# A change to a kernel

A Trainium2 kernel in Tile. Each change is traced through the code before it is run; then its result is given, and at the end why.

## The inputs

From the reference program:

~~~python
D_MODEL = 1024
BATCH = 1
SEQ = 1024
DEPTH = 1
RWKV_WIDTH = D_MODEL // 2
RWKV_HEAD = 64
RWKV_HEADS = RWKV_WIDTH // RWKV_HEAD
DECAY_RANK = 64
AAA_RANK = 64
GATE_RANK = 128
RWKV_SPLITS = (RWKV_WIDTH, 2 * RWKV_WIDTH, 3 * RWKV_WIDTH,
               3 * RWKV_WIDTH + DECAY_RANK, 3 * RWKV_WIDTH + DECAY_RANK + AAA_RANK)
N_RWKV_COLS = 3 * RWKV_WIDTH + DECAY_RANK + AAA_RANK + GATE_RANK
LNX_EPS = 64e-5
S5_WIDTH = D_MODEL // 2
S5_GROUP = 16
S5_GROUPS = S5_WIDTH // S5_GROUP
S5_STATE = 64
STEP_MIN = 1e-3
STEP_MAX = 1e-1
N_IN_COLS = N_RWKV_COLS + S5_WIDTH + 2 * D_MODEL
D_FF = 256 * ((8 * D_MODEL // 3 + 255) // 256)
CONV_WIDTH = 3
NORM_EPS = 1e-6
kernel_name = 'hybrid_rwkv7_s5_gated_merge_convffn'
~~~

The reference program's inputs, by name, type and shape:

~~~text
x: float32 [1, 1024, 1024]
norm_mix_pre: float32 [1, 1024]
norm_mix_post: float32 [1, 1024]
norm_ffn_pre: float32 [1, 1024]
norm_ffn_post: float32 [1, 1024]
w_in: float32 [1, 1024, 4352]
b_gate: float32 [1, 2048]
rwkv_shift_mu: float32 [1, 1792]
rwkv_w0: float32 [1, 512]
rwkv_w2: float32 [1, 64, 512]
rwkv_a0: float32 [1, 512]
rwkv_a2: float32 [1, 64, 512]
rwkv_g2: float32 [1, 128, 512]
rwkv_k_k: float32 [1, 512]
rwkv_k_a: float32 [1, 512]
rwkv_r_k: float32 [1, 8, 64]
rwkv_lnx_w: float32 [1, 512]
rwkv_lnx_b: float32 [1, 512]
s5_a_re: float32 [1, 32, 64]
s5_a_im: float32 [1, 32, 64]
s5_b_re: float32 [1, 32, 64, 16]
s5_b_im: float32 [1, 32, 64, 16]
s5_c_re: float32 [1, 32, 16, 64]
s5_c_im: float32 [1, 32, 16, 64]
s5_d: float32 [1, 512]
s5_log_step: float32 [1, 32]
s5_w_glu: float32 [1, 512, 512]
s5_b_glu: float32 [1, 512]
w_branch_rwkv: float32 [1, 512, 1024]
w_branch_s5: float32 [1, 512, 1024]
w_out: float32 [1, 1024, 1024]
ffn_w_up: float32 [1, 1024, 5632]
ffn_conv_w: float32 [1, 3, 5632]
ffn_conv_b: float32 [1, 5632]
ffn_w_down: float32 [1, 2816, 1024]
~~~

## The kernel

This version passes the check below. Parts that the changes do not touch are left out, as marked.

~~~python
import math
from contextlib import ExitStack
import numpy as np
import concourse.bass as bass
import concourse.tile as tile
from concourse import mybir
F32 = mybir.dt.float32
F32R = mybir.dt.float32r
I32 = mybir.dt.int32
AF = mybir.ActivationFunctionType
ALU = mybir.AluOpType
AX = mybir.AxisListType
# ... lines 13 to 25 left out
VEC = {}
# ... lines 27 to 34 left out
CST = {}
# ... lines 36 to 41 left out
def _constants():
    c = np.zeros((128, NCST), np.float32)
    def put(name, a):
        o, n = CST[name]
        c[:, o:o + n] = a
    p = np.arange(128)
    put("ident", np.eye(128))
    s, t = (p % 64)[:, None], (p % 64)[None, :]
    g = np.where(p[None, :] < 64, s < t, s <= t)
    put("gmask", np.concatenate([g, g[:, 0:64]], axis=1))
    put("ones_bd", (p[:, None] // 64) == (p[None, :] // 64))
    put("nrow", np.broadcast_to(p[None, :], (128, 128)))
    x = np.zeros((128, 8, 32))
    for lane in range(128):
        for i in range(8):
            x[lane, i, 4 * i + lane // 32] = 1
    put("xinit", x.reshape(128, 256))
    put("smask", np.broadcast_to((np.arange(512) % 64 != 0)[None, :], (128, 512)))
    return c
class Kern:
    def __init__(self, tc, a, out, dbg=None):
        self.tc, self.nc, self.a, self.out = tc, tc.nc, a, out
        self.dbg = dbg or {}
        self.n = 0
        tc.cur_priority += 1000000
    def dump(self, name, ap):
        if name in self.dbg:
            self.nc.sync.dma_start(self.dbg[name], ap)
    def nm(self, s):
        self.n += 1
        return f"{s}_{self.n}"
    def t4(self, shape):
        return self.s5p.tile(list(shape), F32, tag="T4", name=self.nm("t4"), bufs=NT4)
    def t2(self, dt=F32, shape=(128, 512)):
        return self.work.tile(list(shape), dt, tag="T2", name=self.nm("t2"))
    def ev(self, shape=(128, 512)):
        return self.evp.tile(list(shape), F32, tag="ev", name=self.nm("ev"))
    def mmp(self):
        return self.ps.tile([128, 1024], F32, tag="mm", name=self.nm("mm"), bufs=2)
    def gmp(self):
        if self.tail:
            self.flip = not self.flip
            return self.mmp()[:, 0:512] if self.flip else self.chp()
        return self.ps.tile([128, 512], F32, tag="gm", name=self.nm("gm"), bufs=self.ngm)
    def rp(self, shape=(128, 512)):
        return self.ps.tile(list(shape), F32, tag="rp", name=self.nm("rp"), bufs=2)
    def chp(self, par=None):
        tag = "ch" if par is None else f"ch{par}"
        return self.ps.tile([128, 512], F32, tag=tag, name=self.nm("ch"), bufs=2)
    def chk(self, bufs=2):
        return self.psx.tile([128, 1024], F32, tag="chk", name=self.nm("chk"), bufs=bufs)
    def chb(self):
        return self.psx.tile([128, 512], F32, tag="chb", name=self.nm("chb"), bufs=2)
    def vec(self, name, i):
        o, _ = VEC[name]
        return self.vecs[:, o + i:o + i + 1]
    def cst(self, name):
        o, n = CST[name]
        return self.csts[:, o:o + n]
    def rsqrt(self, x, n, tag):
        nc = self.nc
        V = nc.vector
        y = self.small.tile([128, n], F32, tag=tag + "y", name=self.nm("rsy"), bufs=2)
        h = self.small.tile([128, n], F32, tag=tag + "h", name=self.nm("rsh"), bufs=2)
        yi = y.bitcast(I32)
        V.tensor_scalar(yi, x.bitcast(I32), 1, None, ALU.logical_shift_right)
        V.tensor_scalar(yi, yi, -1.0, float(0x5F3759DF), ALU.mult, ALU.add)
        for _ in range(3):
            V.tensor_tensor(h, y, y, ALU.mult)
            V.scalar_tensor_tensor(h, h, -0.5, x, ALU.mult, ALU.mult)
            V.scalar_tensor_tensor(y, h, 1.5, y, ALU.add, ALU.mult)
        return y
    def load_w(self, *srcs):
        nc = self.nc
        wh, wl = [], []
        with self.tc.high_priority(HPW):
            for src in srcs:
                for o in range(0, src.shape[1], 512):
                    n = min(512, src.shape[1] - o)
                    h = self.wp.tile([128, 512], F32R, tag="wh", name=self.nm("wh"), bufs=NWH)
# ... lines 122 to 128 stand in the diff
        return wh, wl
    def mm3_steps(self, ps, w, wk, xh, xl, ks=None, first=True, last=True):
        wh, wl = w
        ks = list(ks or range(len(xh)))
        for k in ks:
            j = wk + k
            a0, z0 = first and k == ks[0], last and k == ks[-1]
            self.open += a0 - z0
            o = slice(j % 4 * 128, j % 4 * 128 + 128)
            a, b = wh[j // 4][:, o], wl[j // 4][:, o]
            mm = self.nc.tensor.matmul
            mm(ps, a, xh[k], start=a0, stop=False)
            mm(ps, a, xl[k], start=False, stop=False)
            mm(ps, b, xh[k], start=False, stop=z0)
            yield 0.68
    def skewed(self, tiles, xs, ks, late):
        xh, xl = [x[0] for x in xs], [x[1] for x in xs]
        ps = [self.gmp() for _ in tiles]
        ks = list(ks)
        for p, (w, _) in zip(ps, tiles):
            yield from self.mm3_steps(p, w, 0, xh, xl, ks[:-late], last=False)
        for p, (w, use) in zip(ps, tiles):
            yield from self.mm3_steps(p, w, 0, xh, xl, ks[-late:], first=False)
            use(p)
    def mm3(self, *args):
        for _ in self.mm3_steps(*args):
            pass
    def drive(self, lanes):
        lanes = [[prio, gen, 0.0] for prio, gen in lanes]
        while lanes:
            for lane in lanes:
                prio, gen, ready = lane
                if self.fill and not self.pause and self.credit < 0:
                    continue
                if ready() if callable(ready) else ready <= self.now:
                    with self.tc.high_priority(prio):
                        r = next(gen, None)
                    if r is None:
                        lanes.remove(lane)
                    else:
                        self.now += r[0]
                        self.credit -= PACE * r[0] * (r[2] if len(r) > 2 else 1)
                        lane[2] = r[1] if callable(r[1]) else self.now + r[1]
                    break
            else:
                if not self.background():
                    t = [x[2] for x in lanes if not callable(x[2])]
                    assert t, "no lane can run"
                    self.now = min(t)
    def background(self):
        while self.fill and not self.pause:
            with self.tc.high_priority(self.fill_prio):
                c = next(self.fill[0], None)
            if c is not None:
                self.now += c
                self.credit = min(self.credit + c, CREDIT)
                return True
            self.fill.pop(0)
        return False
    def drain(self, done=None):
        while not (done and done()) and self.background():
            pass
    def split(self, hi, lo, x, eng=None):
        self.nc.scalar.copy(hi, x)
        (eng or self.nc.vector).tensor_tensor(lo, x, hi.bitcast(F32), ALU.subtract)
    def split_half(self, hi, lo, x, eng=None):
        self.nc.scalar.mul(hi, x, 0.5)
        self.nc.vector.scalar_tensor_tensor(lo, x, 0.5, hi.bitcast(F32), ALU.mult, ALU.subtract)
    def hsplit(self, x, k, hp, half=False, eng=None):
        hi = hp.tile([128, 512], F32R, tag=f"hh{k}", name=self.nm("hh"), bufs=1)
        lo = hp.tile([128, 512], F32R, tag=f"hl{k}", name=self.nm("hl"), bufs=1)
        (self.split_half if half else self.split)(hi, lo, x, eng or self.nc.vector)
        return hi, lo
    def sumsq(self, ss, sq, first):
        for tb in range(4):
            self.nc.tensor.matmul(ss[:, tb:tb + 1], sq[:, tb * 128:(tb + 1) * 128], self.ones1,
                                  start=first and tb == 0, stop=True, skip_group_check=True)
    def tm(self):
        return self.nrt.tile([128, 512], F32, tag="Tm", name=self.nm("tm"), bufs=NTM)
    def tx(self):
# ... lines 209 to 249 left out
    def s5_setup(self):
# ... lines 251 to 254 left out
        with self.tc.tile_pool(reuse_waits="tile", name="s5tmp", bufs=1) as pool:
# ... lines 256 to 279 left out
            def exp_parts(x):
# ... lines 281 to 290 left out
                for kk in (k1, k2):
                    i = sm(dt=I32)
                    V.tensor_scalar(i, kk, 127.0, 2.0 ** 23, ALU.add, ALU.mult)
                    out.append(i.bitcast(F32))
# ... lines 295 to 404 left out
    def s5_load(self, b):
        g8 = slice(b * 8, b * 8 + 8)
        self.s5w[b] = []
        for n, j in (("s5_b", 0), ("s5_b", 1), ("s5_c", 0), ("s5_c", 1)):
            t = self.s5c.tile([128, 8, 16], F32, tag=f"{n}{j}", name=self.nm(n), bufs=2)
            self.nc.sync.dma_start(t, self.a[n][j, :, g8, :])
            self.s5w[b].append(t)
    def s5_tables(self, b, d):
# ... lines 413 to 420 left out
            return self.s5p.tile([128, 8, 16], F32, tag="sml", bufs=6, name=self.nm("sml"))
# ... lines 422 to 436 left out
        ca = self.s5p.tile([128, 8, 9, 16], F32, tag="ca", name=self.nm("ca"), bufs=2)
        ct = self.s5p.tile([128, 8, 9, 16], F32, tag="ct", name=self.nm("ct"))
        cb = self.s5p.tile([128, 8, 9, 16], F32, tag="cb", name=self.nm("cb"), bufs=2)
# ... lines 440 to 445 left out
        ct2 = self.s5p.tile([128, 8, 9, 16], F32, tag="ct", name=self.nm("ct"))
# ... lines 447 to 451 left out
        ps = self.chk().rearrange("p (g n) -> p g n", n=128)
        for g in range(8):
            nc.tensor.transpose(ps[:, g], w[:, g], self.cst("ident"))
        A.copy(wT[:, :, 0:2, :], ps.rearrange("p g (a n) -> p g a n", n=64))
        A.mul(wT[:, :, 2, :], ps[:, :, 0:64], -1.0)
        yield 1.0, 0
        kpad = self.s5p.tile([16, 8, 15, 16], F32, tag="kpad", name=self.nm("kpad"))
        G.memset(kpad[:, :, 0:7, :], 0.0)
        ps = self.chk().rearrange("p (g n) -> p g n", n=128)
        for g in range(8):
            mm(ps[0:16, g], bb[:, g, :], ca[:, g, 0:8, :], start=g % 4 == 0, stop=True, skip_group_check=True)
        A.copy(kpad[:, :, 7:15, :], ps[0:16].rearrange("p g (j c) -> p g j c", c=16))
        dg = self.s5p.tile([16, 8, 16], F32, tag="dg", name=self.nm("dg"))
        o, _ = CST["ident"]
# ... lines 466 to 473 left out
        def bc_n(x):
            return x[:, g8].unsqueeze(2).to_broadcast([128, 8, 128])
        V.tensor_tensor(ph, nrow, bc_n(s["fh"]), ALU.mult)
        V.tensor_scalar(cs, ph, MAGIC, -MAGIC, ALU.add, ALU.add)
        V.tensor_tensor(ph, ph, cs, ALU.subtract)
        V.tensor_tensor(sn, nrow, bc_n(s["fl"]), ALU.mult)
        V.tensor_tensor(ph, ph, sn, ALU.add)
        V.tensor_scalar(cs, ph, MAGIC, -MAGIC, ALU.add, ALU.add)
        V.tensor_tensor(ph, ph, cs, ALU.subtract)
        A.activation(cs, ph, AF.Abs)
        A.activation(sn, ph, AF.Sin, scale=SIN_SCALE)
        A.activation(cs, cs, AF.Sin, bias=self.hpi, scale=-SIN_SCALE)
        d.update(ca=ca, cb=cb, cs=cs, sn=sn, toep=toep, wT=wT)
        yield 1.8, T_TRIG
    def s5_batch(self, b, d, ys):
        nc, V, G, A = self.nc, self.nc.vector, self.nc.gpsimd, self.nc.scalar
        s = self.s5
        mm = nc.tensor.matmul
        ca, cb, cs, sn, toep, wT = (d[n] for n in ("ca", "cb", "cs", "sn", "toep", "wT"))
        u8 = self.u8[b]
        z = self.t4(shape=(128, 8, 128))
        G.memset(z[:, :, 0:1], 0.0)
        rot = self.t4(shape=(128, 8, 128))
        yield 0, T_US
        p1, p2 = (self.chk().rearrange("p (g n) -> p g n", n=128) for _ in range(2))
        for p, o in ((p1, 0), (p2, 1)):
            for g in range(8):
                mm(p[:, g], wT[:, g, o:o + 2, :], u8[:, g, :], start=g % 4 == 0, stop=True, skip_group_check=True)
        r2 = self.t4(shape=(128, 8, 128))
        V.tensor_tensor(rot, p1, cs, ALU.mult)
        V.tensor_tensor(r2, p2, sn, ALU.mult)
        V.tensor_tensor(rot, rot, r2, ALU.add)
        for g in range(8):
            gg = b * 8 + g
            V.tensor_tensor_scan(z[:, g, 1:128], s["rho"][:, gg:gg + 1].to_broadcast([128, 127]),
                                 rot[:, g, 0:127], 0.0, ALU.mult, ALU.add)
        V.tensor_tensor(rot, z, sn, ALU.mult)
        V.tensor_tensor(z, z, cs, ALU.mult)
        y8 = self.t4(shape=(128, 8, 128))
        yield 3.6, T_SCAN
        ps = self.chk().rearrange("p (g n) -> p g n", n=128)
        for g in range(8):
            mm(ps[:, g], toep[:, g], u8[:, g, :], start=g % 4 == 0, stop=False, skip_group_check=True)
            mm(ps[:, g], ca[:, g, 1:9, :], z[:, g, :], start=False, stop=False, skip_group_check=True)
            mm(ps[:, g], cb[:, g, 1:9, :], rot[:, g, :], start=False, stop=True, skip_group_check=True)
        A.copy(y8, ps)
        for th in range(2):
            A.dma_start(ys[th].rearrange("c g j n -> j c g n"), y8[:, :, th * 64:th * 64 + 64])
        yield 5.4, 0
    def rwkv_setup(self):
        nc = self.nc
        self.S = [self.rk.tile([128, 2, 64], F32, name=f"S{g}") for g in range(2)]
        for g in range(2):
            nc.gpsimd.memset(self.S[g], 0.0)
    def tg(self, tag, bufs, shape=(128, 512), dt=F32, pool=None):
        return (pool or self.rk).tile(list(shape), dt, tag=tag, name=self.nm(tag), bufs=bufs)
    def rwkv_tiles(self, d, g, th):
        d.update(g=g, th=th)
        pool = self.rk if g else self.rka
        d["ar"] = self.tg("ar", 1, (128, 2, 8, 128), pool=pool)
        d["bk"] = self.tg("bk", 1, (128, 2, 8, 128), pool=self.rka)
        d["gr"] = self.tg("gr", 1, (128, 2, 8, 2, 128), pool=pool)
        d["v"] = {}
        d["pt"] = self.tg("pt", 2, (128, 8, 2))
        d["md"] = self.dram.tile([2, 2, 16, 32, 32], F32, tag="md", name=self.nm("md"), bufs=3)
        d["bv"] = self.dram.tile([2, 128, 512], F32, tag="bv", name=self.nm("bv"), bufs=3)
    def rwkv_front(self, d, u):
        nc, V, G, A = self.nc, self.nc.vector, self.nc.gpsimd, self.nc.scalar
        mm = nc.tensor.matmul
        o = slice(d["th"] * 512, d["th"] * 512 + 512)
        p = 2 * d["g"] + u
        ar, bk = d["ar"][:, u], d["bk"][:, u]
        ar0, ar1, bk0, bk1 = [[x[HS[h], :, HS[h ^ j]] for h in range(2)] for x in (ar, bk) for j in range(2)]
        gf = d["gr"][:, u].rearrange("p c h t -> p (c h t)")
        kk, yb, pe = gf[:, 0:512], gf[:, 512:1024], gf[:, 1024:1544].rearrange("p (c t) -> p c t", t=65)
        def c64(x):
            return x.rearrange("p (c t) -> p c t", t=64)
        def ld(src, q=nc.sync):
            t = self.tg("ld", NLD)
            q.dma_start(t, src[:, o])
# ... lines 554 to 559 stand in the diff
        for tb in range(4):
            mm(st[:, tb], kk[:, tb * 128:(tb + 1) * 128], self.cst("ones_bd")[:, 0:128:64], start=tb == 0, stop=True,
               skip_group_check=True)
        sv = self.small.tile([128, 8], F32, tag="sv", name=self.nm("sv"), bufs=2)
        V.tensor_scalar(sv, st.rearrange("p a b -> p (a b)"), 1e-24, None, ALU.max)
        y = self.rsqrt(sv, 8, "pr")
        scan = V.tensor_tensor_scan(tz, self.cst("smask"), tz, 0.0, ALU.mult, ALU.add)
        if self.levelled is not None:
            self.tc.add_manual_dep(scan.ins, self.levelled.ins.name, ORDER)
        G.memset(pe[:, :, 0:1], 1.0)
        A.activation(pe[:, :, 1:65], c64(tz), AF.Exp, scale=-0.5 * CDEC)
        A.activation(tz, tz, AF.Exp, scale=0.5 * CDEC)
        G.tensor_copy(d["pt"][:, :, u], pe[:, :, 64])
        tk = self.tg("ld", NLD)
        A.activation(tk, ta, AF.Identity, bias=self.ka_1[:, p:p + 1], scale=self.ka_h[:, p:p + 1])
        V.tensor_tensor(tk, tk, k, ALU.mult)
        for h, sl in enumerate(HS):
            V.tensor_tensor(ar1[h], c64(r)[sl], pe[sl, :, 1:65], ALU.mult)
            V.tensor_tensor(bk1[h], c64(tk)[sl], c64(tz)[sl], ALU.mult)
        yield 0.9, T_KN, 1.5
        kb = self.rp()
        A.copy(c64(yb), y.unsqueeze(2).to_broadcast([128, 8, 64]))
        for tb in range(4):
            nc.tensor.transpose(kb[:, tb * 128:(tb + 1) * 128], yb[:, tb * 128:(tb + 1) * 128], self.cst("ident"))
        V.scalar_tensor_tensor(kk, k, self.vec("k_k", p), kb, ALU.mult, ALU.mult)
        for h, sl in enumerate(HS):
            V.scalar_tensor_tensor(ar0[h], c64(kk)[sl], -1.0, pe[sl, :, 0:64], ALU.mult, ALU.mult)
        V.scalar_tensor_tensor(kk, ta, 1.0, kk, ALU.add, ALU.mult)
        for h, sl in enumerate(HS):
            V.scalar_tensor_tensor(bk0[h], c64(kk)[sl], 0.5, c64(tz)[sl], ALU.mult, ALU.mult)
        v = ld(self.RKV[8 + p], G)
        yield 0.5, T_BK
        gm = [self.cst("gmask")[:, x].unsqueeze(1).to_broadcast([128, 4, 128]) for x in (slice(0, 128), slice(64, 192))]
        for q in range(2):
            yield 0, lambda: self.now >= self.masked
            self.masked = self.now + 1.8 + T_GR
            ps = [self.rp((128, 4, 128)) for h in range(2)]
            for c in range(4 * q, 4 * q + 4):
                for h, sl in ((0, slice(0, 64)), (1, slice(64, 128))):
                    mm(ps[h][:, c % 4], bk[sl, c], ar[sl, c], start=c % 4 == 0, stop=True, skip_group_check=True)
            for h in range(2):
                V.tensor_tensor(d["gr"][:, u, 4 * q:4 * q + 4, h], ps[h], gm[h], ALU.mult)
            yield 1.8, T_GR
        for blk in range(2):
            md = d["md"][u, blk].rearrange("(c h) q t -> h q c t", h=2)
            for h in range(2):
                sl = slice(64 * h + 32 * blk, 64 * h + 32 * blk + 32)
                nc.gpsimd.dma_start(md[h], d["gr"][sl, u, :, h, sl])
        V.scalar_tensor_tensor(r, r, self.vec("r_k", p), tk, ALU.mult, ALU.mult)
        pb = self.rp()
        mm(pb, self.cst("ones_bd"), r, start=True, stop=True)
        V.tensor_tensor(r, pb, v, ALU.mult)
        nc.gpsimd.dma_start(d["bv"][u], r)
        d["v"][u] = v
        yield 0.55, 1.5
    def rwkv_nat(self, d):
        nc, A = self.nc, self.nc.scalar
        mm = nc.tensor.matmul
        ident = self.cst("ident")
        o = slice(d["th"] * 512, d["th"] * 512 + 512)
        d["bkn"] = self.tg("bkn", 1, (128, 2, 8, 128))
        d["UV"] = self.tg("UV", 1, (128, 8, 2, 2, 64))
        for u in range(2):
            v = d["v"][u]
            for q in range(2):
                ps = self.rp((128, 4, 128))
                for c in range(4):
                    nc.tensor.transpose(ps[:, c], d["bk"][:, u, 4 * q + c], ident)
                A.copy(d["bkn"][:, u, 4 * q:4 * q + 4], ps)
                yield 0.5, 0
                ps = self.rp((128, 4, 128))
                for c in range(4):
                    b = 4 * q + c
                    if b == 0:
                        mm(ps[64:128, c], v[:, 0:64], ident, start=True, stop=True, skip_group_check=True)
                        mm(ps[0:64, c], v[:, 448:512], ident, start=True, stop=True, skip_group_check=True)
                    else:
                        nc.tensor.transpose(ps[:, c], v[:, 64 * b - 64:64 * b + 64], ident)
                for h in range(2):
                    A.copy(d["UV"][HS[1 - h], 4 * q:4 * q + 4, h, u], ps[HS[1 - h], :, HS[h]])
                yield 0.5, 0.8
    def rwkv_inv(self, d):
        nc, V, A = self.nc, self.nc.vector, self.nc.scalar
        mt = self.tg("mt", 1, (128, 2, 1024), pool=self.rka)
        x = self.tg("x", 1, (128, 2, 8, 32), pool=self.rka)
        for rr in range(4):
            nc.gpsimd.dma_start(mt[32 * rr:32 * rr + 32], d["md"].rearrange("u b c q t -> (b c) u (q t)"))
        A.copy(x, self.cst("xinit").rearrange("p (s t) -> p s t", t=32).unsqueeze(1).to_broadcast([128, 2, 8, 32]))
        mt = mt.rearrange("p u (q t) -> p u q t", t=32)
        for q in range(31):
# ... lines 650 to 652 left out
            V.tensor_tensor(tv, x[:, :, 0:ns, q:q + 1].to_broadcast([128, 2, ns, m]),
                            mt[:, :, q:q + 1, q + 1:32].to_broadcast([128, 2, ns, m]), ALU.mult)
# ... lines 655 to 665 left out
    def rwkv_level(self, d):
# ... lines 667 to 673 left out
        for h, sl in enumerate(top):
# ... lines 675 to 677 left out
        steps = ((lambda u, c, h: mm(p1[u][bot[h], c], gr[top[h], u, c, h, bot[h]], xz[top[h], u, c], start=c == 0, **kw),
                  lambda u, h: A.copy(xz[bot[h], u], p1[u][bot[h], 0:8])),
                 (lambda u, c, h: mm(p0[u][top[h], c], xz[bot[h], u, c], gr[bot[h], u, c, h, bot[h]], start=c == 0, **kw),
                  lambda u, h: A.copy(gr[top[h], u, :, h, bot[h]], p0[u][top[h], 0:8])))
# ... lines 682 to 691 left out
    def rwkv_chain(self, d):
# ... lines 693 to 701 left out
        def values(pg, c, u):
            for _, h, sl, ot in uh[0:2]:
                mm(pg[sl, u], gr[ot, u, c, h, sl], UV[ot, (c + h) % 8, h, u], start=u == 0, **kw)
        def keep(pg):
            t = self.small.tile([128, 2, 64], F32, tag="p1", name=self.nm("p1"), bufs=2)
            A.copy(t, pg)
            return t
        _, pg, _ = banks()
# ... lines 710 to 713 left out
        for c in range(8):
# ... lines 715 to 718 left out
            for u in range(2):
                for _, h, sl, ot in uh[0:2]:
                    mm(pa[sl, u], ar[sl, u, c, sl], S[sl, u], start=u == 0, **kw)
                if c < 7:
                    values(pg, c + 1, u)
            V.tensor_tensor(p1, p1, pa, ALU.add)
            if c < 7:
                nxt = keep(pg)
            spt = self.small.tile([128, 2, 64], F32, tag="spt", name=self.nm("spt"), bufs=1)
            for u in range(2):
                A.mul(spt[:, u], S[:, u], pt[:, c, u:u + 1])
            yield 0.45, T_CH
            for u, h, sl, ot in uh:
                mm(pu[sl, u], gr[sl, u, c, h, sl], p1[sl, u], start=u == 0, **kw)
            for u, h, sl, ot in uh:
                mm(py[ot, u], ar[sl, u, c, ot], S[sl, u], start=c == 7 and u == 0, **kw)
            V.tensor_copy(UV[0:64, c, 0], pu[0:64])
            A.copy(UV[64:128, (c + 1) % 8, 1], pu[64:128])
            yield 0.45, T_CH
            for u, h, sl, ot in uh:
                mm(py[ot, u], gr[:, u, c, h, ot], UV[:, (c + h) % 8, h, u], start=False, **kw)
            o = 64 * (c % 2)
            for h in range(2):
                A.copy(d["yn"][o:o + 64, c // 2, :, h], py[HS[1 - h]])
            for u, h, sl, ot in uh:
                mm(psn[sl, u], bkn[:, u, c, sl], UV[:, (c + h) % 8, h, u], start=False, **kw)
            for u in range(2):
                V.scalar_tensor_tensor(S[:, u], psn[:, u], pt[:, c, u:u + 1], spt[:, u], ALU.mult, ALU.add)
            yield 0.65, T_CH
    def urgent(self, gen):
        while True:
            with self.tc.high_priority(HPN - HP2):
                r = next(gen, None)
            if r is None:
                return
            yield r
    def rwkv_out(self, d):
        th = d["th"]
        nc, V, G, A = self.nc, self.nc.vector, self.nc.gpsimd, self.nc.scalar
        o = slice(th * 512, th * 512 + 512)
        final = th == 1 and d["g"] == 1
        ts = []
        def factors(u):
            r = []
            for src in (d["bv"][u], self.TG[2 * d["g"] + u][:, o]):
                t = self.tg("ld", NLD)
                (G if final else nc.sync).dma_start(t, src)
                r.append(t)
            return r
        if final:
            ts = [factors(u) for u in range(2)]
        yn = d["yn"].rearrange("p c u h i -> p (c u h) i")
        mean = self.small.tile([128, 16], F32, tag="lm", name=self.nm("lm"), bufs=2)
        V.tensor_reduce(mean, yn, AX.X, ALU.add)
        V.tensor_scalar(mean, mean, 1.0 / 64, None, ALU.mult)
        V.tensor_tensor(yn, yn, mean.unsqueeze(2).to_broadcast([128, 16, 64]), ALU.subtract)
        var = self.small.tile([128, 16], F32, tag="lv", name=self.nm("lv"), bufs=2)
        for j in range(2):
            sq = self.tg("ld", NLD, (128, 8, 64))
            A.activation(sq, yn[:, 8 * j:8 * j + 8], AF.Square)
            V.tensor_reduce(var[:, 8 * j:8 * j + 8], sq, AX.X, ALU.add)
        V.tensor_scalar(var, var, 1.0 / 64, 64e-5, ALU.mult, ALU.add)
        y = self.rsqrt(var, 16, "or")
        V.tensor_tensor(yn, yn, y.unsqueeze(2).to_broadcast([128, 16, 64]), ALU.mult)
        yield 0, T_LF if final else T_LN
        for u in range(2):
            p = 2 * d["g"] + u
            ps = self.rp((128, 4, 128))
            for c in range(4):
                nc.tensor.transpose(ps[:, c], d["yn"][:, c, u], self.cst("ident"))
            y1 = self.tg("ld", NLD)
            A.activation(y1, ps.rearrange("p c t -> p (c t)"), AF.Identity, bias=self.vec("lnx_b", p),
                         scale=self.vec("lnx_w", p))
            for t, op in zip(ts[u] if final else factors(u), (ALU.add, ALU.mult)):
                V.tensor_tensor(y1, y1, t, op)
            if final:
                self.br[p] = self.pair(1, p)
                self.split(*self.br[p], y1)
            elif d["g"]:
                self.kept.append(y1)
# ... lines 799 to 806 stand in the diff
                yield from self.mm3_steps(ps, w, 0, [h[0] for h in self.h[th]], [h[1] for h in self.h[th]])
                use(th, ps)
            if between and th:
                between()
    def load_x(self, th, pool):
        xs = []
        for k in range(NK):
            x = pool.tile([128, 512], F32, name=self.nm("x"), tag="x", bufs=16)
            self.nc.sync.dma_start(x, self.a["x"][k * 128:k * 128 + 128, th * 512:th * 512 + 512])
            xs.append(x)
        return xs
    def norm(self, th, xs, pool):
        nc = self.nc
        ss = self.chk()[:, 0:512]
        for k in range(0, NK, 2):
            sq = [pool.tile([128, 512], F32, tag="sq", name=self.nm("sq"), bufs=8) for _ in range(2)]
            for i in range(2):
                nc.scalar.activation(sq[i], xs[k + i], AF.Square)
            nc.vector.tensor_tensor(sq[0], sq[0], sq[1], ALU.add)
            self.sumsq(ss, sq[0], k == 0)
            yield
        y = self.rstd(ss, 1e-6, 1.0 / D)
        yield
        bc = self.chk()[:, 0:512]
        self.spread(bc, y)
        h = []
        for k in range(NK):
            nc.vector.scalar_tensor_tensor(xs[k], xs[k], self.vec("g_mix_pre", k), bc, ALU.mult, ALU.mult)
            h.append(self.hsplit(xs[k], k, self.hp[th]))
        self.h[th] = h
    def shifted(self, ps, mt, th):
        V = self.nc.vector
        y = self.ev()
        mu = self.vec("mu", mt)
        self.nc.scalar.activation(y, ps, AF.Identity, scale=self.mu1[:, mt:mt + 1])
        V.scalar_tensor_tensor(y[:, 1:512], ps[:, 0:511], mu, y[:, 1:512], ALU.mult, ALU.add)
        if th == 0:
            V.tensor_copy(self.last[:, mt:mt + 1], ps[:, 511:512])
        else:
            V.scalar_tensor_tensor(y[:, 0:1], self.last[:, mt:mt + 1], mu, y[:, 0:1], ALU.mult, ALU.add)
        return y
    def shifted_into(self, xs, mt):
        nc = self.nc
        def use(th, ps):
            y = self.shifted(ps, mt, th)
            if mt == 12:
                nc.scalar.activation(y[0:64], y[0:64], AF.Tanh)
            else:
                nc.scalar.activation(y, y, AF.Tanh, scale=0.5)
                nc.gpsimd.tensor_scalar(y, y, 1.0, 0.5, ALU.add, ALU.mult)
            xs.append((self.lx(), self.lx()))
            self.split(*xs[-1], y)
        return use
    def lowrank(self, xs, js):
        nc = self.nc
        for j, hb, dst in js:
            w = self.load_w(self.a["w_lr"][j])
            for th in range(2):
                for p in range(4):
                    ps = self.gmp()
                    yield from self.mm3_steps(ps, w, p, [xs[th][0]], [xs[th][1]])
                    t = self.ev()
                    if hb is None:
                        nc.scalar.copy(t, ps)
                    else:
                        nc.scalar.activation(t, ps, AF.Tanh, bias=self.hb[hb][:, p:p + 1], scale=0.5)
# ... lines 873 to 884 stand in the diff
                yield c
                if i % n == n - 1:
                    c = next(b, None)
                    if c is not None:
                        yield c
            yield from b
        self.load_u8(self.stored)
        xs = [[], []]
        yield from self.inproj((12, self.shifted_into(xs[0], 12)))
        yield from mixed(self.rkv(0), self.lowrank(xs[0], ((0, "w0", self.TZ), (1, "a0", self.TA))), 3)
# ... lines 895 to 902 stand in the diff
            self.nc.scalar.activation(t, ps, AF.Tanh, bias=self.hb["b_gate"][:, m:m + 1], scale=0.5)
            self.nc.gpsimd.dma_start(self.GT[m][:, th * 512:th * 512 + 512], t)
        yield from self.inproj(*((18 + m, lambda th, ps, m=m: use(m, th, ps)) for m in ms),
                               between=self.merge_values if 15 in ms else None)
    def load_u8(self, b):
        self.nc.sync.dma_start(self.u8[b], self.US[b].rearrange("i c g n -> (i c) g n"))
        self.s5_in_done = b
    def s5_in(self, bs, th, ws):
        xh, xl = [h[0] for h in self.h[th]], [h[1] for h in self.h[th]]
        ps = [self.gmp() for _ in bs]
        for _ in zip(*(self.mm3_steps(p, w, 0, xh, xl) for p, w in zip(ps, ws))):
            yield 1.36
        for b, p in zip(bs, ps):
            y = self.ev((128, 8, 64))
            self.nc.scalar.copy(y.rearrange("p i n -> p n i"), p.rearrange("p (n j) -> p n j", j=8)[:, :, ::-1])
            self.nc.sync.dma_start(self.US[b].rearrange("i c g n -> (c g) i n")[:, :, th * 64:th * 64 + 64], y)
    def s5_ws(self, bs):
        return [self.load_w(self.a["w_in"][14 + b]) for b in bs]
    def start(self, xp):
        tc = self.tc
        def go(gen, n=1):
            for _ in range(n):
                with tc.high_priority(HPN if gen in norms else HPW):
                    next(gen, None)
        with tc.high_priority(HPN):
            xs = [self.load_x(0, xp)]
            self.setup()
            norms = [self.norm(0, xs[0], xp)]
        with tc.high_priority(HPW):
            ws = [self.s5_ws((2, 3))]
        go(norms[0], 6)
        with tc.high_priority(HPW):
            xs.append(self.load_x(1, xp))
            norms.append(self.norm(1, xs[1], xp))
        with tc.high_priority(HPN - 50000):
            self.s5_setup()
        with tc.high_priority(HP):
            self.nc.sync.dma_start(self.csts[:, 128:NCST], self.a["cst"][:, 128:NCST])
            self.s5w = {}
            self.s5_load(0)
            self.s5_load(1)
        a = self.s5_in((2, 3), 0, ws[0])
        go(a, 8)
        with tc.high_priority(HPW):
            ws.append(self.s5_ws((0, 1)))
        go(a)
        b = self.s5_in((0, 1), 0, ws[1])
        go(b)
        for _ in range(4):
            go(norms[1])
            go(b)
        go(norms[1])
        go(b, 1)
        go(norms[1])
        go(b, 3)
        c = self.s5_in((0, 1), 1, ws[1])
        go(c, 9)
        for b in range(2):
            self.load_u8(b)
    def s5_rest(self):
        yield from self.s5_in((2, 3), 1, self.s5_ws((2, 3)))
        yield 0
        self.load_u8(2)
        self.stored = 3
    def pair(self, where, k):
        hp = self.hp[where]
        return tuple(hp.tile([128, 512], F32R, tag=f"{n}{k}", name=self.nm(n), bufs=1) for n in ("hh", "hl"))
    def lx(self):
        return self.lxp.tile([128, 512], F32R, tag="lx", name=self.nm("lx"))
    def s5_y(self, t, b, th):
        self.nc.gpsimd.dma_start(t, self.YU[b][th].rearrange("c g j n -> (c g) j n"))
        y = self.nc.scalar.activation(t, t, AF.Gelu_apprx_tanh)
        if self.squared is not None:
            self.tc.add_manual_dep(y.ins, self.squared.ins.name, ORDER)
        return t.rearrange("p j n -> p n j")
    def s5_split(self, hi, lo, y):
        r = [x.rearrange("p (n j) -> p n j", j=8) for x in (hi, lo)]
        self.nc.scalar.copy(r[0], y)
        self.nc.vector.tensor_tensor(r[1], y, r[0].bitcast(F32), ALU.subtract)
    def glu_tile(self, m, xs, t, y, to, ahead=False):
        nc = self.nc
        w = self.load_w(self.a["w_glu"][m])
        if ahead:
            y = lambda v=y(): v
        ps = self.gmp()
        yield from self.mm3_steps(ps, w, 0, [x[0] for x in xs], [x[1] for x in xs])
        t3 = t.rearrange("p (n j) -> p n j", j=8)
        nc.scalar.activation(t, ps, AF.Tanh, bias=self.hb["b_glu"][:, m:m + 1], scale=0.5)
        nc.vector.scalar_tensor_tensor(t3, t3, 1.0, y(), ALU.add, ALU.mult)
        self.split_half(*to, t)
    def gate(self, j, m, th, br, t, out):
        nc = self.nc
        w = self.load_w(self.a["w_br"][j, m])
        (nc.gpsimd if th else nc.sync).dma_start(t, self.GT[8 * j + m][:, th * 512:th * 512 + 512])
        ps = self.gmp()
        yield from self.mm3_steps(ps, w, 0, [b[0] for b in br], [b[1] for b in br])
# ... lines 999 to 1008 left out
    def merge_values(self):
        if not self.xs0:
            for b in range(4):
                y = self.hp[1].tile([128, 8, 64], F32, tag=f"hh{b}", name=self.nm("y"), bufs=1)
                y = self.s5_y(y, b, 0)
                self.xs0.append(self.pair(1, 4 + b))
# ... lines 1015 to 1017 left out
        for k in range(2):
            self.br0.append(self.value(k, 0))
        for k, y in enumerate(self.kept):
            self.br0.append(self.pair(1, 2 + k))
            self.split(*self.br0[-1], y)
    def merge(self, mg):
# ... lines 1024 to 1029 left out
        for i in range(NK + MGAP):
            if i < NK:
                first.append(self.hp[0].tile([128, 512], F32, tag=f"h{'lh'[i // 4]}{i % 4}", name=self.nm("hl"), bufs=1))
                yield from self.gate(0, i, 0, br[0:4], first[i], first[i])
            if MGAP <= i < MGAP + 4:
                m = i - MGAP
                br.append(self.pair(0, 4 + m))
                yield from self.glu_tile(m, xs, self.ev(), lambda: self.s5_y(self.ev(s8), m, 0), br[4 + m])
        for m in range(NK):
            mg.append(self.pair(1, (m + 4) % NK))
# ... lines 1040 to 1044 left out
    def s5_inputs(self, xs):
        s8 = (128, 8, 64)
        for b in range(4):
            y = self.s5_y(self.et(s8), b, 1)
            xs.append(self.slots("ex", b))
# ... lines 1050 to 1058 left out
    def out_glu(self, mg):
        for m in range(NK):
            yield from self.outproj_tile(0, m, mg, self.mx0)
            for _ in range(2):
                if self.glu and m >= 4 and self.now >= self.glu_ready:
                    yield from self.glu.pop(0)
    def merge_s5(self, first):
        while self.glu:
            yield from self.glu.pop(0)
        for m in range(NK):
# ... lines 1069 to 1073 left out
            first.append(self.early.tile([128, 512], F32, tag=f"ex{m}", name=self.nm("e"), bufs=1))
# ... lines 1075 to 1080 left out
    def merge_rk(self, first, mg):
# ... lines 1082 to 1084 left out
        for m in range(NK):
            mg.append(self.slots("eb", m) if m < 4 else [self.t2(F32R), self.t2(F32R)])
            yield from self.merged_sum(0, m, 1, self.br, first[m], self.t2(), mg[m])
        self.merged = True
    def post_norm(self, src, y, th, gain, resid, store, squares=None):
# ... lines 1090 to 1092 left out
        def load(k):
            if k < NK:
                xs.append(self.tx())
# ... lines 1096 to 1101 left out
        for k in range(NK):
# ... lines 1103 to 1106 left out
            if squares is not None:
                sq.append(self.square_into(sq[-1] if sq and th == 0 else None, y))
# ... lines 1109 to 1111 left out
        if squares is not None:
            yield 0, T_N2 if th else T_N5
            for i, x in enumerate(sq if th else sq[-1:]):
                self.sumsq(squares, x, i == 0)
                yield 0.5, T_N4
    def outproj_tile(self, th, m, mg, mx):
        w = self.load_w(self.a["w_out"][m])
        ps = self.gmp()
        yield from self.mm3_steps(ps, w, 0, [x[0] for x in mg], [x[1] for x in mg])
        self.outproj_end(th, m, mx, ps)
    def outproj_end(self, th, m, mx, ps):
        nc, hp = self.nc, self.hp[th]
        y = hp.tile([128, 512], F32, tag=f"hl{m}", name=self.nm("mx"), bufs=1)
        nc.scalar.copy(y, ps)
        mx.append(y)
# ... lines 1127 to 1131 left out
    def outproj(self, th, mg, mx):
        yield from self.skewed([(self.load_w(self.a["w_out"][m]), lambda ps, m=m: self.outproj_end(th, m, mx, ps))
# ... lines 1134 to 1168 left out
    def prep_t(self):
        V, q = self.nc.vector, self.nc.sync
        def keep(n, j, x):
            hi, lo = [self.topp.tile([128, 512], F32R, tag=f"{c}{n}{j}", name=self.nm("t"), bufs=1) for c in "hl"]
            self.split(hi, lo, x)
            self.T[n].append((hi, lo))
# ... lines 1175 to 1189 left out
    def ahead(self):
        for i in range(NFIRST + 2, FT):
            w = self.load_w(self.a["w_up"][i][:, 512:1024])
# ... lines 1193 to 1195 left out
            self.nc.scalar.copy(t, ps)
# ... lines 1197 to 1201 left out
        nc.scalar.activation(y, ps, AF.Identity, bias=self.vec("cb", i), scale=self.vec("cw2", i))
# ... lines 1203 to 1210 left out
    def up1_steps(self, i, th):
        w = self.load_w(self.a["w_up"][i])
        ps = self.gmp()
        yield from self.mm3_steps(ps, w, 0, [h[0] for h in self.h[th]], [h[1] for h in self.h[th]])
        return self.conv1(ps, i, th)
    def up1_pair(self, i, th):
        y = []
        yield from self.skewed([(self.load_w(self.a["w_up"][j]), lambda ps, j=j: y.append(self.conv1(ps, j, th)))
# ... lines 1219 to 1256 left out
    def product(self, ps, w, xs, first):
        (wh, wl), o = w
        mm = self.nc.tensor.matmul
        for k, (xh, xl) in enumerate(xs):
# ... lines 1261 to 1264 left out
    def fast_up(self, begun):
# ... lines 1266 to 1268 left out
        def keep(n, i, ps):
            t = self.hp[1].tile([128, 512], F32, tag=f"h{'hl'[i % 2]}{n}", name=self.nm("p"), bufs=1)
            A.copy(t, ps)
# ... lines 1272 to 1278 left out
        def finish(d):
            i = d["i"]
            self.product(d["b"], d["w"][4], xs[4], False)
            A.copy(d["val"][:, 0:512], d["b"])
# ... lines 1283 to 1329 left out
    def down(self, dq0, dqf, dqt, dqa, dqs, dqb):
# ... lines 1331 to 1341 left out
        def a_(t, mh, kh, g):
            for q, k in enumerate(groups[g]):
                nc.sync.dma_start(t[:, q * 512:q * 512 + 512], self.a["w_down"][kh * HF + k][:, mh * 512:mh * 512 + 512])
            return t
        def b_(t, kh, th, g):
            for q, k in enumerate(groups[g]):
# ... lines 1348 to 1351 left out
        cA, cT, cS, cB = [[None] * ng for _ in range(4)]
# ... lines 1353 to 1408 left out
        def product(prep, ps, first, evict, between=lambda g: None):
            for g in range(ng):
# ... lines 1411 to 1419 left out
                between(g)
# ... lines 1421 to 1428 left out
        def resid(th):
            xs = []
            for m in range(0, NK, 2):
                t = cache("T" if th == 0 else "A", (0, 1, 3, 4)[m // 2])
                for q in range(2):
                    x = t[:, q * 512:q * 512 + 512]
                    nc.sync.dma_start(x, self.X1[(m + q) * 128:(m + q) * 128 + 128, th * 512:th * 512 + 512])
                    xs.append(x)
# ... lines 1437 to 1444 left out
        f = [[None] * NK for _ in range(2)]
        b, x = [bank(m) for m in range(4)], [bank(4 + m) for m in range(4)]
        def keep1(m):
            f[0][m] = ft(f"p{m}")
            A.copy(f[0][m], b[m])
# ... lines 1450 to 1452 left out
        def keep2(m):
            f[1][m] = ft(f"q{m}")
            A.copy(f[1][m], b[m])
        def c22(m):
            y = f[1][4 + m] = ft(f"r{m}")
            A.copy(y, b[m])
            add(y, y, x[m])
        def c21(m):
            y = f[0][4 + m] = ft(f"s{m}")
            A.copy(y, b[m])
            squares(0, y)
            squares(1, f[1][4 + m])
        def c12(m):
# ... lines 1466 to 1468 left out
            else:
                last.append(acc[1])
                acc[1] = None
                squares(1, f[1][m])
        def middle(g):
# ... lines 1474 to 1478 left out
            elif g == 1:
# ... lines 1480 to 1482 left out
                A.copy(d["bc"], bc)
            elif g == 3:
# ... lines 1485 to 1501 left out
    def build(self):
        tc, nc = self.tc, self.nc
        with tc.tile_pool(reuse_waits="tile", name="const", bufs=1) as self.const, tc.tile_pool(reuse_waits="tile", name="small", bufs=1) as self.small, \
# ... lines 1505 to 1520 left out
            with tc.manual_schedule(engines={mybir.EngineType.PE}), \
                    tc.tile_pool(reuse_waits="tile", name="pad", bufs=1, side="right") as pad:
                self.nc.gpsimd.memset(pad.tile([128, 40], F32, name="pad"), 0.0)
                with tc.tile_pool(reuse_waits="tile", name="hp0", bufs=1, side="right") as hp0, \
                        tc.tile_pool(reuse_waits="tile", name="hp1", bufs=1, side="right") as hp1, ExitStack() as tops:
                    self.hp = (hp0, hp1)
                    with ExitStack() as low:
# ... lines 1528 to 1540 left out
                        self.y1, self.T = [None] * NK, [[] for _ in range(4)]
# ... lines 1542 to 1544 left out
                        self.fill.append(self.first_units(1))
                        self.drain()
                        begun = {}
                        for i in (NFIRST, NFIRST + 1):
                            wh, wl = self.load_w(self.a["w_up"][i])
# ... lines 1550 to 1570 left out
    def front_half(self):
# ... lines 1572 to 1577 left out
        self.squared = None
        self.s5_in_done, self.stored, self.mixed_in, self.open = -1, None, False, 0
        with tc.tile_pool(reuse_waits="tile", name="lxp", bufs=4) as self.lxp, tc.tile_pool(reuse_waits="tile", name="s5c", bufs=1) as self.s5c, \
# ... lines 1581 to 1588 left out
            with tc.tile_pool(reuse_waits="tile", name="s5p", bufs=1) as self.s5p:
                self.s5d = [{} for _ in range(4)]
# ... lines 1591 to 1594 left out
        self.rka = self.early_stack.enter_context(tc.tile_pool(reuse_waits="tile", name="rka", bufs=1, side="right"))
        with tc.tile_pool(reuse_waits="tile", name="rk", bufs=1) as self.rk, tc.tile_pool(reuse_waits="tile", name="evb", bufs=NEV) as self.evp, \
# ... lines 1597 to 1599 left out
            self.ds = [{} for _ in range(4)]
# ... lines 1601 to 1619 left out
    def prep_lane(self, u):
        for i, d in enumerate(self.ds):
# ... lines 1622 to 1635 left out
    def chain_lane(self, mg):
        out = None
        for i, d in enumerate(self.ds):
# ... lines 1639 to 1647 left out
            if i == 3:
                self.early_stack.close()
                self.early = self.early_stack.enter_context(self.tc.tile_pool(reuse_waits="tile", name="early", bufs=1, side="right"))
                self.first, self.br = [], [None] * 4
                self.opened = True
                self.fill.append(self.merge_s5(self.first))
# ... lines 1654 to 1693 left out
ORDER = mybir.DependencyInfo(mybir.DependencyClass.NoSync, mybir.DependencyReason.SCHED_ONLY)
# ... lines 1695 to 1698 left out
_INS = ("x", "w_in", "vec", "cst", "w_lr", "w_glu", "w_br", "w_out", "w_up", "w_down",
        "s5_a", "s5_ls", "s5_b", "s5_c", "s5_d")
def _layout(i):
# ... lines 1702 to 1704 left out
    q = np.arange(f["w_in"].shape[1])
    q[14 * 128:18 * 128] = 14 * 128 + p
    f["w_in"] = f["w_in"][:, q]
# ... lines 1708 to 1722 left out
    return {
        "x": np.ascontiguousarray(f["x"].T), "w_in": tiles(f["w_in"]), "vec": np.ascontiguousarray(vec),
# ... lines 1725 to 1748 left out
~~~

## The check

Each version is built for the chip and then run in the instruction-level simulator with its race detector on. The run must end, and the outputs must be finite and agree with the reference within bounds. A version can fail by a data race, a semaphore race, a deadlock, NaN or inf, wrong values, a read of memory that it has not written, or a refusal by the build. The simulator fills memory that was never written with NaN and refuses most reads of bytes that still belong to an earlier tile. Tile gives a tile its slot at its first write; tiles of one tag take their slots in the order in which the code first writes them, while other ready work may be reordered; a deadlock over slots is found when the kernel is built.

## Change 1, to the kernel above

~~~diff
--- before.py
+++ after.py
@@ -122,7 +122,7 @@
                     l = self.wp.tile([128, 512], F32R, tag="wl", name=self.nm("wl"), bufs=NWL)
                     f = self.wp.tile([128, 512], F32, tag="wf", name=self.nm("wf"), bufs=NWF)
                     nc.sync.dma_start(f[:, :n], src[:, o:o + n])
-                    nc.scalar.copy(h[:, :n], f[:, :n])
+                    self.last_wh = nc.scalar.copy(h[:, :n], f[:, :n])
                     nc.vector.tensor_tensor(l[:, :n], f[:, :n], h[:, :n].bitcast(F32), ALU.subtract)
                     wh.append(h)
                     wl.append(l)
@@ -554,6 +554,8 @@
             return t
         k, tz, ta, r = (ld(x) for x in (self.RKV[4 + p], self.TZ[p], self.TA[p], self.RKV[p]))
         self.squared = A.activation(kk, k, AF.Square, scale=self.vec("k_k", p))
+        if d["g"] == d["th"] == 0:
+            self.tc.add_manual_dep(self.squared.ins, self.last_wh.ins.name, ORDER)
         yield 0, T_LD
         yield 0, lambda: not self.leveling
         st = self.rp((128, 4, 2))
@@ -799,8 +801,8 @@
             else:
                 nc.sync.dma_start(self.YR[p][:, o], y1)
             yield 0.5, 0
-    def inproj(self, *jobs, between=None):
-        ws = [self.load_w(self.a["w_in"][mt]) for mt, _ in jobs]
+    def inproj(self, *jobs, between=None, ws=None):
+        ws = ws or [self.load_w(self.a["w_in"][mt]) for mt, _ in jobs]
         for th in (1, 0) if between else (0, 1):
             for w, (_, use) in zip(ws, jobs):
                 ps = self.gmp()
@@ -873,12 +875,18 @@
                     if dst is self.TZ:
                         nc.gpsimd.tensor_scalar(t, t, 1.0, 1.0, ALU.add, ALU.mult)
                     nc.gpsimd.dma_start(dst[p][:, th * 512:th * 512 + 512], t)
-    def rkv(self, p):
-        for mt in (4 + p, p, 8 + p):
+    def rkv(self, *ps):
+        mts = [mt for p in ps for mt in (4 + p, p, 8 + p)]
+        ws = [self.load_w(self.a["w_in"][mts[0]])]
+        for n, mt in enumerate(mts):
+            if len(ps) > 1:
+                ws += [self.load_w(self.a["w_in"][m]) for m in mts[n + 1:n + 2]]
+            elif n:
+                ws.append(self.load_w(self.a["w_in"][mt]))
             def use(th, ps):
                 y = self.shifted(ps, mt, th)
                 self.nc.gpsimd.dma_start(self.RKV[mt][:, th * 512:th * 512 + 512], y)
-            yield from self.inproj((mt, use))
+            yield from self.inproj((mt, use), ws=[ws[n]])
     def mix_in(self):
         def mixed(a, b, n):
             for i, c in enumerate(a):
@@ -895,8 +903,7 @@
         yield from self.inproj((13, self.shifted_into(xs[1], 13)))
         yield from mixed(self.rkv(1), self.lowrank(xs[1], ((2, None, self.TG),)), 4)
         self.mixed_in = True
-        for p in (2, 3):
-            yield from self.rkv(p)
+        yield from self.rkv(2, 3)
     def gate_tiles(self, *ms):
         def use(m, th, ps):
             t = self.ev()
~~~

### Trace

**Step 1. The hunks.**
- Hunk 1, `load_w`: the ScalarE copy into `h` is kept in `self.last_wh`. No slot (`wh`, `wl`, `wf`) changes.
- Hunk 2, `rwkv_front`: for g = th = 0 (both u), the ScalarE Square into `kk` gets an ORDER edge involving `last_wh`. It touches the order on ScalarE.
- Hunk 3, `inproj`: optional `ws`, otherwise it loads as before.
- Hunk 4, `rkv`: takes several p, loads its own weights, and with more than one p loads the next tile before the current tile's matmuls. It touches the slots of `wh`, `wl` and `wf`.
- Hunk 5, `mix_in`: `rkv(2)` then `rkv(3)` becomes `rkv(2, 3)`.

**Step 2. Does `last_wh` exist and have the right kind?** `start` calls `self.s5_ws((2, 3))`, which runs `load_w`, before any lane of the rwkv part. `rkv` and `lowrank` call it again. The value is what `nc.scalar.copy` returns, and the edge uses `.ins.name`, as `self.levelled.ins.name` does on an engine instruction. `self.squared.ins` is already used in `s5_y`. Both ends are ScalarE instructions, so a NoSync edge gives queue order on one strict FIFO engine. No data depends on it, so the lack of a semaphore leaves nothing unordered.

**Step 3. Which way does the edge run?** `add_manual_dep(scan.ins, self.levelled.ins.name, ORDER)` is written at the trace of `scan`, naming an instruction traced earlier. The new call has the same form: Square is placed after the copy. The copy is traced before Square, so the edge goes backwards in trace order, as data edges do.

**Step 4. Can that edge close a cycle through slots?** The copy writes `h` and may have to wait for a `wh` slot, which frees when the old tile's matmuls are done. PE is under `manual_schedule`, so PE runs in trace order. The cycle would need an old tile whose matmuls are traced after Square's consumers, such as `mm(st[:, tb], kk...)`.

The largest holdings by hand: in `rkv(0)` mixed with `lowrank`, an rkv tile holds two `wh` (1024 columns: eight k blocks, `j // 4` is 0 or 1), and `w_lr[j]` holds one if its width is 512, as `w, p` with p up to 3 suggests. When the next rkv tile loads, the former rkv tile's sixteen steps are already traced. Live at that moment are one old and two new, three in all.

`s5_ws((2, 3))` loads two tiles, four `wh`, before the first step of `s5_in`. That version builds with PE in trace order, so NWH and NWL are at least 4. The slot wanted by `last_wh` therefore belongs to a tile whose matmuls are traced earlier than the copy. Those matmuls need only earlier instructions: `xh`, `xl`, earlier weights and PSUM slots freed by evictions traced earlier. None needs Square. The cycle does not form in the mixed part.

**Step 5. Same question for a prefetched tile in `rkv(2, 3)`.** `mts` = [6, 2, 10, 7, 3, 11].
- n = 0: `ws` = [w6], then `mts[1:2]` adds w2. Four `wh` live; the previous loads are from `rkv(1)` and the `lowrank` of TG. `mixed` ends with `yield from b`, so both generators are exhausted and all their matmuls traced.
- n = 1: loads w10 before w2's matmuls. Live: w2, w10; w6's two `th` passes are traced. Four again.
- n = 3: loads w3 with w7 live.
- n = 5: `mts[6:7]` is empty, and w11 is already in `ws[5]`.

The peak is four `wh` and four `wl`, within the bound of step 4. The `wf` tile is read only by the copy and the subtract inside `load_w`; no matmul reads it. If Square of u = 1 is traced in this stretch and `last_wh` is the prefetched copy, its slot came from tile n−1 or older, whose matmuls are all traced. No loop arises there either.

**Step 6. Is the fill generator alone in loading?** `background` draws only from `self.fill[0]` until it ends, so no other filler loads between. The printed lane code (`rwkv_front`, `rwkv_nat`, `rwkv_chain`, `rwkv_out`) calls no `load_w`. Lines 1601 to 1693 are partly left out. The change leaves nothing loaded beyond the end of `rkv`, so the next fill item starts as before.

**Step 7. Indices and closures.** `ws[n]` at n = 2 is the third entry: one initial plus one at each of n = 0, 1 gives three before n = 2 adds a fourth, and `ws[2]` is w10, matching `mts[2]` = 10. With one p: n = 0 has `ws[0]`; n = 1 appends the tile for mt; `ws[1]` is it. `use` captures `mt` late, but `yield from self.inproj(...)` finishes before `mt` moves. Its own `ps` parameter shadows the outer tuple, while `len(ps)` sits outside `use`. `inproj` iterates `zip(ws, jobs)` with one element each. `ws or [...]` gets a non-empty list. The comprehension variable `m` leaks nowhere.

**Step 8. Do DRAM writes still precede their reads?** `RKV[mt]` is written by `use` in the order 6, 2, 10, 7, 3, 11, as before, with the same yields. `self.mixed_in = True` stands in the same place. The gate of the prep lane is left out, but `self.now` and the credit see the same values, since `load_w` yields nothing. The traced positions of `ld(self.RKV[4 + p])` do not move relative to the writes.

**Step 9. Do the other ORDER edges combine badly?** `s5_y` places a Gelu after `self.squared`. The chain becomes weight copy, Square, Gelu. A cycle would need the weight copy to await a Gelu traced later. In `glu_tile` the load precedes `y()`, yet its copy could be `last_wh` only if traced before the g = th = 0 Square, and the copy itself does not read that Gelu. Its slot comes from older tiles. The scan's edge on `levelled` is on VectorE and names older work. All these edges point back in trace order.

**Step 10. PSUM and tile lifetime.** No PSUM tile, start flag or bank moves. Square's input `k` stays in its `ld` slot somewhat longer. Its release depends on later VectorE work of the same front, while `last_wh` touches none of the `ld` slots. Each prefetched `h` and `l` is written by `load_w` before the matmul reads it, and Tile tracks that access.

**Step 11. Weighing.** The forecast is a pass. The riskiest new access is the early write of the next tile's `wh` and `wl` while the current ones are unread, joined to the Square edge. It is closed by the four live tiles that `return [self.load_w(self.a["w_in"][14 + b]) for b in bs]` already requires. What remains is a slot deadlock from interplay with the unseen lane code, which no printed line supports.

Verdict before the run: it passes the check (chance of passing: 88 in 100).

### Result

The version passed the check.

## Why change 1 passed

A near version deadlocked:

~~~text
DeadlockException: Deadlock detected!
Tile ca_393_1663 (needed by I-1666, InstTensorTensor from kernel.py::441) is waiting for a slot of tag 'ca' of pool 's5p' (bufs=2); all of that tag's slots are held by ca_242_984, ca_325_1326.
Tile cb_395_1665 (needed by I-1670, InstTensorTensor from kernel.py::441) is waiting for a slot of tag 'cb' of pool 's5p' (bufs=2); all of that tag's slots are held by cb_244_986, cb_327_1328.
Tile wh_298_1239 (needed by I-1243, InstTensorCopy from kernel.py::125) is waiting for a slot of tag 'wh' of pool 'wp' (bufs=4); all of that tag's slots are held by wh_285_1205, wh_288_1211, wh_291_1217, wh_294_1223.
[cut]
~~~

From that version to this one:

~~~diff
--- before.py
+++ after.py
@@ -555,4 +555,6 @@
         k, tz, ta, r = (ld(x) for x in (self.RKV[4 + p], self.TZ[p], self.TA[p], self.RKV[p]))
         self.squared = A.activation(kk, k, AF.Square, scale=self.vec("k_k", p))
+        if d["g"] == d["th"] == 0:
+            self.tc.add_manual_dep(self.squared.ins, self.last_wh.ins.name, ORDER)
         yield 0, T_LD
         yield 0, lambda: not self.leveling
@@ -878,5 +880,8 @@
         ws = [self.load_w(self.a["w_in"][mts[0]])]
         for n, mt in enumerate(mts):
-            ws += [self.load_w(self.a["w_in"][m]) for m in mts[n + 1:n + 2]]
+            if len(ps) > 1:
+                ws += [self.load_w(self.a["w_in"][m]) for m in mts[n + 1:n + 2]]
+            elif n:
+                ws.append(self.load_w(self.a["w_in"][mt]))
             def use(th, ps):
                 y = self.shifted(ps, mt, th)
~~~

The tight place is the `wh` tag, which has four slots. A `w_in` tile of 1024 columns takes two, and `load_w` of a `w_lr` tile takes at least one.

In the near version `rkv` always prefetched. In the mixed part the first `w_in` tile and the next filled `wh_285_1205`, `wh_288_1211`, `wh_291_1217` and `wh_294_1223`. After three steps `mixed` called `next(b, None)`, and `lowrank` asked for `wh_298_1239`. The names fit: each block takes three numbers, and one more goes to the `gm` tile before 298.

`manual_schedule(engines={mybir.EngineType.PE})` keeps PE in code order. The lowrank matmuls are written in the middle of the current tile's steps, before the remaining matmuls that would free any of the four slots. PE waits for the weight, and the weight waits for later PE work. The `ca` and `cb` waits are likely stalled behind this.

`if len(ps) > 1:` prevents it. `rkv(0)` and `rkv(1)` load a tile only when its turn comes, so two `w_in` slots and the lowrank slot make three. Prefetch remains only in `rkv(2, 3)`, which runs unmixed and peaks at exactly four.

The deciding rule, slots held until their readers while PE keeps code order, comes from the code and the message. The ORDER edge adds no slot, and nothing in the message involves it.

On a chip. No chip run of this version is shown, and a pass in the simulator leaves that open.

The trace in hindsight. The forecast was right. Steps 4 and 5 decided it: three `wh` slots in the mixed part, four in `rkv(2, 3)`. Recounting confirms both, and the message's `bufs=4` confirms "at least 4". One reason in step 4 is false: that `s5_ws((2, 3))` loads four `wh` before the first step does not alone need four slots, because that first pair is used in one pass only and its first block is free before the last block is needed. The pair `(0, 1)` in `ws[1]` does need four, because both `s5_in` passes read all its blocks, so the bound in step 4 stands. The final step credits the `s5_ws` list for capacity and does not name `if len(ps) > 1:`, the line that keeps the mixed part at three. Step 4 took the width of `w_lr` from `w, p`, a sound guess. Step 6 and the edge argument of step 9 rested partly on left-out lane code; the pass settles that the build finds no cycle there.

To carry over. When a weight prefetch is added to a generator that another generator interleaves with, add up the slots of both at every point where either loads. With PE in code order, a load must not need a slot whose last reading matmul is written after its own first matmul.
